# A change to a kernel

A Trainium2 kernel in Tile for eight cores. Each change is traced through the code before it is run; then its result is given, and at the end why.

## The inputs

From the reference program:

~~~python
D_MODEL = 2048
BATCH = 1
SEQ = 256
DEPTH = 2
N_MEM = 256
EPS = 1e-6
N_EVEN = (DEPTH + 1) // 2
N_ODD = DEPTH // 2
SB_HEADS = 4
SB_HEAD_DIM = 256
SB_WIDTH = SB_HEADS * SB_HEAD_DIM
SB_BLOCK = 128
SB_MASK_VALUE = -1e4
POOL_WINDOWS = (2, 4, 8, 16)
POOL_GROUPS = len(POOL_WINDOWS)
POOL_WIDTH = D_MODEL - SB_WIDTH
POOL_GROUP_DIM = POOL_WIDTH // POOL_GROUPS
EVEN_IN = 3 * SB_WIDTH + POOL_WIDTH
GLA_HEADS = 4
GLA_KEY_DIM = D_MODEL // 2
GLA_VAL_DIM = D_MODEL
GLA_HK = GLA_KEY_DIM // GLA_HEADS
GLA_HV = GLA_VAL_DIM // GLA_HEADS
GLA_GATE_RANK = 16
GLA_GATE_NORMALIZER = 16.0
GLA_CHUNK = 64
ODD_IN = 2 * GLA_KEY_DIM + 2 * GLA_VAL_DIM + GLA_GATE_RANK
X_HEADS = 4
X_HEAD_DIM = D_MODEL // X_HEADS
D_FF = -(-8 * D_MODEL // (3 * 256)) * 256
kernel_name = "stickbreak_pool_gla_hybrid_trunk"
F32 = jnp.float32
_drawn_inputs = setup_float32
def setup_float32(seed: int = 0) -> dict:
    key = jax.random.key(0)
    ks = jax.random.split(key, 20)
    def nrm(k, shape, fan_in):
        return jax.random.normal(k, shape, F32) * (fan_in ** -0.5)
    D = D_MODEL
    return {
        "x": jax.random.normal(ks[0], (BATCH, SEQ, D), F32),
        "mem": jax.random.normal(ks[1], (BATCH, N_MEM, D), F32),
        "norms": 1.0 + 0.1 * jax.random.normal(ks[2], (DEPTH, 6, D), F32),
        "mem_norm": 1.0 + 0.1 * jax.random.normal(ks[3], (D,), F32),
        "even_w_in": nrm(ks[4], (N_EVEN, D, EVEN_IN), D),
        "pool_w": nrm(ks[5], (N_EVEN, POOL_GROUPS, POOL_GROUP_DIM, POOL_GROUP_DIM), POOL_GROUP_DIM),
        "pool_scale": 1.0 + 0.1 * jax.random.normal(ks[6], (N_EVEN, POOL_WIDTH), F32),
        "even_w_out": nrm(ks[7], (N_EVEN, D, D), D),
        "odd_w_in": nrm(ks[8], (N_ODD, D, ODD_IN), D),
        "gla_gate_w": nrm(ks[9], (N_ODD, GLA_GATE_RANK, GLA_KEY_DIM), GLA_GATE_RANK),
        "gla_gate_b": 0.1 * jax.random.normal(ks[10], (N_ODD, GLA_KEY_DIM), F32),
        "gla_gnorm": 1.0 + 0.1 * jax.random.normal(ks[11], (N_ODD, GLA_HV), F32),
        "odd_w_out": nrm(ks[12], (N_ODD, GLA_VAL_DIM, D), GLA_VAL_DIM),
        "xattn_wq": nrm(ks[13], (DEPTH, D, D), D),
        "xattn_wk": nrm(ks[14], (DEPTH, D, D), D),
        "xattn_wv": nrm(ks[15], (DEPTH, D, D), D),
        "xattn_wo": nrm(ks[16], (DEPTH, D, D), D),
        "ffn_w_gate": nrm(ks[17], (DEPTH, D, D_FF), D),
        "ffn_w_up": nrm(ks[18], (DEPTH, D, D_FF), D),
        "ffn_w_down": nrm(ks[19], (DEPTH, D_FF, D), D_FF),
    }
def setup_float32(seed=0):
    import zlib
    import numpy as np
    out = dict(_drawn_inputs(seed))
    spreads = {}
    factors = {}
    for name, (base, spread) in spreads.items():
        noise = np.random.default_rng([zlib.crc32(name.encode()), seed]).standard_normal(out[name].shape)
        drawn = base * np.exp(spread * noise) if base else spread * noise
        out[name] = __import__('jax').numpy.asarray(drawn.astype(out[name].dtype))
    for name, factor in factors.items():
        out[name] = (out[name] * factor).astype(out[name].dtype)
    return out
def setup_inputs():
    return {k: jnp.asarray(v).astype(jnp.bfloat16) for k, v in setup_float32(0).items()}
~~~

## The kernel

This version passes the check below.

~~~python
import numpy as np
import concourse.bass as bass
from concourse import mybir
from concourse.replica_groups import get_cc_xor_peer_info
ALL = ("core_a", "core_b", "hbm")
BF = mybir.dt.bfloat16
F32 = mybir.dt.float32
ACTF = mybir.ActivationFunctionType
OP = mybir.AluOpType
ET = mybir.EngineType
D = 2048
EPS = 1e-6
GROUPS = [list(range(8))]
NEG = -1e4
NSLOT = 14
AHEAD = 0.6
WARM = 0.5
SET = "natural_log_exp_and_others"
BIG = 3e38
def input_shard_spec():
    col = (None, None, ALL)
    return {
        "x": col,
        "mem": col,
        "norms": col,
        "mem_norm": (ALL,),
        "even_w_out": col,
        "odd_w_out": col,
        "gla_gate_w": col,
        "gla_gate_b": (None, ALL),
        "gla_gnorm": (None, "hbm"),
        "pool_w": (None, ("core_a", "core_b"), None, None),
        "pool_scale": (None, ("core_a", "core_b")),
        "xattn_wq": col,
        "xattn_wk": col,
        "xattn_wv": col,
        "xattn_wo": col,
        "ffn_w_gate": col,
        "ffn_w_up": col,
        "ffn_w_down": (None, ALL, None),
    }
def _core_table():
    t = np.zeros((8, 128, 2 + 384), np.float32)
    q = np.arange(256)[None, :]
    k = np.arange(256)[:, None]
    for c in range(8):
        s = c % 2
        w = (2, 4, 8, 16)[c // 2]
        band = np.where((k <= q) & (k > q - w), 1.0 / np.minimum(q + 1, w), 0.0) - (k == q)
        t[c, :, 0] = 1 - s
        t[c, :, 1] = s
        t[c, :, 2:130] = s * band[:128, :128]
        t[c, :, 130:258] = s * band[:128, 128:]
        t[c, :, 258:386] = s * band[128:, 128:]
    return t
def Y(lat=0.0, *need, bulk=False):
    return lat, need, bulk
def kernel(tc, ins, outs):
    Kernel(tc, ins, outs).run()
class Kernel:
    def __init__(self, tc, ins, outs):
        self.tc, self.nc, self.ins, self.out = tc, tc.nc, ins, outs[0]
    def bc(self, dst, src, pattern, kind="repeat"):
        sem = self.sems.pop(0)
        inc = self.cc.remote_dma_broadcast_einops(dst, src, remote_sem=sem, **{kind: pattern})
        self.cc.wait_inc(sem, inc, acquire=[dst])
    def p2p(self, dst_of, src, acquire, own=False):
        sem, done = self.sems.pop(0), self.sems.pop(0)
        n = 32 if own else 16
        for arm in self.tc.SwitchCoreId([ET.Pool], n=128):
            par = arm.logical & 1
            p = get_cc_xor_peer_info(arm.logical, 1)
            self.cc.remote_dma(dst_of(par), src, remote_sem=sem, local_sem=done, pid=p.peer_pid, routing_id=p.peer_routing_id, dma_engine_mask=p.peer_dma_mask)
            if own:
                self.cc.remote_dma(dst_of(par), src, remote_sem=sem, local_sem=done, pid=arm.pa.pnc, routing_id=arm.pa.rid, dma_engine_mask=0xFFFF)
        self.cc.wait_inc(sem, n, acquire=acquire)
        self.sent.append((done, n, src))
        if len(self.sent) > 2:
            self.settle()
    def settle(self):
        done, n, src = self.sent.pop(0)
        self.cc.wait_inc(done, n, acquire_for_writing=[src], block_collective=True)
    def bank(self):
        return self.pacc.tile([128, 512], F32, name="acc", tag="acc")
    def small(self, shape, dt=F32):
        return self.psm.tile(shape, dt, name="psm", tag="psm")
    SHARED = {(256, F32): ("f1", 8), (256, BF): ("b1", 6), (128, F32): ("fh", 6)}
    OWN = {"gr", "hsrc0", "hsrc1", "ssrc0", "ssrc1", "gss0", "gss1", "kt", "vt"}
    def wt(self, shape, name, dt=BF, bufs=2):
        n = int(np.prod(shape[1:]))
        own = name in self.OWN or (n, dt) not in self.SHARED or shape[0] != 128
        if own:
            return self.wk.tile(shape, dt, name=name, tag=name, bufs=bufs)
        tag, nb = self.SHARED[(n, dt)]
        return self.wk.tile(shape, dt, name=name, tag=tag, bufs=nb)
    def rep_b(self, ap, n):
        return ap.unsqueeze(1).to_broadcast([128, n, ap.shape[-1]])
    def mm(self, out, lhsT, rhs, start, stop):
        n = int(np.prod(rhs.shape[1:]))
        self.clock += n * (0.00208 if rhs.dtype == F32 else 0.00052)
        return self.nc.tensor.matmul(out, lhsT, rhs, start=start, stop=stop, skip_group_check=True)
    def run(self):
        tc, nc = self.tc, self.nc
        with (
            tc.sbuf_pool(name="const", bufs=1) as self.cp,
            tc.sbuf_pool(name="wts", bufs=1) as self.wp,
            tc.sbuf_pool(name="work", bufs=2) as self.wk,
            tc.tile_pool(name="pacc", bufs=4, space=bass.MemoryType.PSUM) as self.pacc,
            tc.tile_pool(name="psm", bufs=4, space=bass.MemoryType.PSUM) as self.psm,
        ):
            self.buffers()
            with tc.collective(replica_groups=GROUPS, shared_outs=[b[:] for b in self.shared], sems=84) as self.cc:
                self.sems = list(self.cc.sems)
                with tc.manual_schedule(engines={ET.PE, ET.Activation, ET.DVE, ET.Pool, ET.SP}):
                    self.body()
    def buffers(self):
        cp = self.cp
        self.shared = []
        def sh(shape, name, dt=BF):
            t = cp.tile(shape, dt, name=name)
            self.shared.append(t)
            return t
        self.hG = [sh([128, 8, 2, 128], f"hG{t}") for t in range(2)]
        self.oG = [sh([128, 8, 2, 128], f"oG{t}") for t in range(2)]
        flat = [o[:].rearrange("p r j f -> p (r j f)") for o in self.oG]
        self.rG = [[f[:, 1024 * j:1024 * j + 1024].rearrange("p (r f) -> p r f", r=8) for j in range(2)] for f in flat]
        self.mG = sh([128, 8, 2, 256], "mG")
        self.stG = [[sh([8, 128], f"stG{t}{g}", F32) for g in range(2)] for t in range(2)]
        self.stM = sh([8, 256], "stM", F32)
        self.qk = [sh([128, 2, 2, 128], f"qk{t}") for t in range(2)]
        self.xS = [sh([128, 256], f"xS{t}", F32) for t in range(2)]
        self.gS = [sh([128, (t + 1) * 128], f"gS{t}", F32) for t in range(2)]
        self.oS = [sh([1, 128], f"oS{t}", F32) for t in range(2)]
        self.stgen = [0, 0]
        self.cur_h = self.hG
    def consts(self):
        nc, cp, ins = self.nc, self.cp, self.ins
        g = nc.gpsimd
        self.ident = cp.tile([128, 128], BF, name="ident")
        g.memset(self.ident[:], 1.0)
        g.affine_select(out=self.ident[:], in_=self.ident[:], pattern=[[-1, 128]], compare_op=OP.is_equal, fill=0.0, base=0, channel_multiplier=1)
        self.ones_c = cp.tile([128, 1], BF, name="ones_c")
        g.memset(self.ones_c[:], 1.0)
        self.ones8 = cp.tile([8, 128], F32, name="ones8")
        g.memset(self.ones8[:], 1.0 / D)
        self.ones1 = cp.tile([1, 128], F32, name="ones1")
        g.memset(self.ones1[:], 1.0 / 512)
        self.eps = cp.tile([128, 1], F32, name="eps")
        g.memset(self.eps[:], EPS)
        self.onesf = cp.tile([128, 128], F32, name="onesf")
        g.memset(self.onesf[:], 1.0)
        self.tri = cp.tile([128, 128], F32, name="tri")
        g.affine_select(out=self.tri[:], in_=self.onesf[:], pattern=[[-1, 128]], compare_op=OP.is_ge, fill=0.0, base=0, channel_multiplier=1)
        self.cap = cp.tile([128, 256], F32, name="cap")
        g.memset(self.cap[:], BIG)
        g.affine_select(out=self.cap[:, 128:256], in_=self.cap[:, 128:256], pattern=[[1, 128]], compare_op=OP.is_gt, fill=NEG, base=0, channel_multiplier=-1)
        self.caus = cp.tile([128, 256], F32, name="caus")
        g.memset(self.caus[:], 1.0)
        g.affine_select(out=self.caus[:, 128:256], in_=self.caus[:, 128:256], pattern=[[1, 128]], compare_op=OP.is_ge, fill=0.0, base=0, channel_multiplier=-1)
        self.rst = cp.tile([128, 128], F32, name="rst")
        g.memset(self.rst[:], 1.0)
        g.memset(self.rst[:, 0:1], 0.0)
        g.memset(self.rst[:, 64:65], 0.0)
    def load_small(self):
        nc, cp, ins = self.nc, self.cp, self.ins
        pid = nc.sync.partition_id()
        self.pid = pid
        self.dmas = []
        self.sent = []
        self.arrive = {}
        self.loaded = 0.0
        self.xin = cp.tile([128, 2, 256], BF, name="xin")
        nc.sync.dma_start(out=self.xin[:], in_=ins["x"][0].rearrange("(t p) c -> p t c", p=128))
        rows = cp.tile([38, 128], BF, name="rows")
        nc.scalar.dma_start(out=rows[0:24, :], in_=ins["norms"].rearrange("l i (j p) -> (l i j) p", p=128))
        nc.scalar.dma_start(out=rows[24:26, :], in_=ins["mem_norm"].rearrange("(j p) -> j p", p=128))
        nc.scalar.dma_start(out=rows[26:28, :], in_=ins["gla_gnorm"].rearrange("o (j p) -> (o j) p", p=128))
        nc.sync.dma_start(out=rows[28:29, :], in_=ins["gla_gate_b"][:, :])
        nc.sync.dma_start(out=rows[29:31, :], in_=ins["pool_scale"].rearrange("o (j p) -> (o j) p", p=128))
        self.rows = rows
        self.memin = cp.tile([128, 2, 256], BF, name="memin")
        nc.sync.dma_start(out=self.memin[:], in_=ins["mem"][0].rearrange("(t p) c -> p t c", p=128))
        table = nc.inline_tensor(_core_table())
        self.ctab = cp.tile([128, 386], F32, name="ctab")
        nc.sync.dma_start(out=self.ctab[:], in_=table[bass.ds(pid, 1), :, :].rearrange("o p f -> (o p) f"))
    def slot(self, name):
        return self.wp.tile([128, 2048], BF, name=name, tag="w", bufs=NSLOT)
    def wdma(self, out, in_):
        d = self.nc.sync.dma_start(out=out, in_=in_)
        mb = int(np.prod(out.shape)) * 2 / 2**20
        left = AHEAD
        for prev, pmb in reversed(self.dmas):
            left -= pmb
            if left < 0:
                info = mybir.DependencyInfo(mybir.DependencyClass.Sync, mybir.DependencyReason.DATA)
                self.tc.add_manual_dep(d.ins, prev.ins.name, info, reason="few loads in flight")
                break
        self.dmas.append((d, mb))
        self.loaded += mb
    def eta(self):
        return 4.0 + 3.9 * self.loaded
    def load_w(self, name, src, n=256):
        per = 2048 // n
        res = []
        v = src.rearrange("(j p) c -> p j c", p=128)
        for i in range(16 // per):
            t = self.slot(f"{name}_{i}")[:].rearrange("p (j c) -> p j c", c=n)
            self.wdma(t, v[:, i * per:(i + 1) * per, :])
            res.append(t)
        self.arrive[name] = self.eta()
        return lambda k: res[k // per][:, k % per, :]
    def load_in0(self):
        off = (self.pid % 2) * 1024 + (self.pid // 2) * 256
        src = self.ins["even_w_in"][0]
        wa, self.win0v = [self.load_w(f"win0{i}", src[:, bass.ds(off + 2048 * i, 256)]) for i in range(2)]
        self.win0 = lambda k, c: wa(k)[:, 128 * c:128 * c + 128]
    def load_in1(self):
        nc, pid = self.nc, self.pid
        src = self.ins["odd_w_in"][0]
        self.w1a = self.cp.tile([128, 16, 16], BF, name="w1a")
        self.wdma(self.w1a[:], src[:, 6144:6160].rearrange("(j p) c -> p j c", p=128))
        self.gw = self.cp.tile([16, 128], BF, name="gw")
        nc.sync.dma_start(out=self.gw[:], in_=self.ins["gla_gate_w"][0])
        self.w1k = self.load_w("w1k", src[:, bass.ds(pid * 128 + 1024, 128)], 128)
        self.w1q = self.load_w("w1q", src[:, bass.ds(pid * 128, 128)], 128)
        self.w1v = self.load_w("w1v", src[:, bass.ds(pid * 256 + 2048, 256)])
        self.w1r = self.load_w("w1r", src[:, bass.ds(pid * 256 + 4096, 256)])
    def xw(self, which, l):
        return self.load_w(f"w{which}{l}", self.ins["xattn_w" + which][l])
    def load_up(self, l):
        nc, ins = self.nc, self.ins
        gs = []
        for i in range(8):
            t = self.wp.tile([128, 2, 1408], BF, name=f"wgu{i}", tag="gu", bufs=8)
            rs = slice(256 * i, 256 * i + 256)
            self.wdma(t[:, :, 0:704], ins["ffn_w_gate"][l, rs, :].rearrange("(j p) c -> p j c", p=128))
            self.wdma(t[:, :, 704:1408], ins["ffn_w_up"][l, rs, :].rearrange("(j p) c -> p j c", p=128))
            gs.append(t)
            self.arrive[f"gu{l}{i}"] = self.eta()
        return gs
    def load_down(self, l):
        nc, ins = self.nc, self.ins
        wd = []
        for i in range(6):
            t = self.slot(f"wd{i}")
            if i == 0:
                self.wdma(t[64:128, :], ins["ffn_w_down"][l, 0:64, :])
                self.wdma(t[0:64, :], ins["ffn_w_down"][l, 0:64, :])
            else:
                self.wdma(t[:], ins["ffn_w_down"][l, 128 * i - 64:128 * i + 64, :])
            wd.append(t)
        self.arrive[f"wd{l}"] = self.eta()
        return wd
    def prologue(self):
        nc, cp = self.nc, self.cp
        nc.scalar.preload_act_table_set(SET)
        pc = self.small([128, 38], BF)
        nc.tensor.transpose(pc[:, 0:31], self.rows[0:31, :], self.ident[0:31, 0:31])
        self.cols = cp.tile([128, 38], F32, name="cols")
        nc.vector.tensor_copy(out=self.cols[:, 0:31], in_=pc[:, 0:31])
    def prep_pool(self):
        nc, cp = self.nc, self.cp
        m0, m1 = self.ctab[:, 0:1], self.ctab[:, 1:2]
        self.poolw = cp.tile([128, 2, 256], BF, name="poolw")
        for a in range(2):
            nc.vector.tensor_scalar(out=self.poolw[:, a, :], in0=self.pw[:, a, :], scalar1=m1, scalar2=None, op0=OP.mult)
            ps = self.poolw[:, a, 128 * a:128 * a + 128]
            nc.vector.scalar_tensor_tensor(out=ps, in0=self.ident[:], scalar=m0, in1=ps, op0=OP.mult, op1=OP.add)
        self.oscale = cp.tile([128, 2], F32, name="oscale")
        nc.vector.tensor_scalar(out=self.oscale[:], in0=self.cols[:, 29:31], scalar1=m1, scalar2=m0, op0=OP.mult, op1=OP.add)
    def gcol(self, l, i, j):
        k = (l * 6 + i) * 2 + j
        return self.cols[:, k:k + 1]
    def stat_send(self, src_sq, dst, n=128, J=2):
        nc = self.nc
        row = self.small([1, n])
        for j in range(J):
            self.mm(row[:], self.ones_c[:], src_sq[:, j, :], j == 0, j == J - 1)
        rs = self.wt([1, n], f"srow{n}", F32, 2 if n == 128 else 1)
        nc.vector.tensor_copy(out=rs[:], in_=row[:])
        self.bc(dst, rs[:], "R p f -> S (R p) f")
    def rstd(self, psum, n, name, bufs=2):
        nc = self.nc
        r = self.wt([128, n], name, F32, bufs)
        nc.scalar.activation(out=r[:], in_=psum, func=ACTF.Ln, bias=self.eps[:])
        nc.scalar.activation(out=r[:], in_=r[:], func=ACTF.Exp, scale=-0.5)
        return r
    def rep_stat(self, st, n, name, bufs=2):
        ps = self.small([128, n])
        self.mm(ps[:], self.ones8[:], st, True, True)
        return self.rstd(ps[:], n, name, bufs=bufs)
    def col_stat(self, st, name):
        ps = self.small([128, 1])
        self.mm(ps[:], st, self.ones8[:, 0:1], True, True)
        return self.rstd(ps[:], 1, name)
    def next_st(self, t):
        g = self.stgen[t] % 2
        self.stgen[t] += 1
        return self.stG[t][g]
    def send_h(self, t, h):
        self.bc(self.hG[t][:], h, "R p j f -> S p R j f")
    def start_x(self, t):
        nc = self.nc
        ps = self.small([128, 2, 128], BF)
        for j in range(2):
            nc.tensor.transpose(ps[:, j, :], self.xin[:, t, 128 * j:128 * j + 128], self.ident[:])
        xs = self.cp.tile([128, 2, 128], F32, name=f"xs{t}")
        h = self.wt([128, 2, 128], f"hsrc{t}")
        for j in range(2):
            nc.vector.tensor_scalar(out=h[:, j, :], in0=ps[:, j, :], scalar1=self.gcol(0, 0, j), scalar2=None, op0=OP.mult)
        self.send_h(t, h[:])
        sq = self.wt([128, 2, 128], "sq")
        nc.scalar.activation(out=sq[:], in_=ps[:], func=ACTF.Square)
        nc.vector.tensor_copy(out=xs[:], in_=ps[:])
        self.xs[t] = xs
        st = self.next_st(t)
        self.cur_st[t] = st
        return lambda: self.stat_send(sq, st[:])
    def hk(self, t, k):
        return self.hG[t][:, k // 2, k % 2, :]
    def start_mem(self):
        nc = self.nc
        mt, sq = [self.wt([128, 8, 128], f"a2a{j}", bufs=1)[:, 0:4, :].rearrange("p (j h) f -> p j (h f)", j=2) for j in range(2)]
        for t in range(2):
            ps = self.small([128, 2, 128], BF)
            for j in range(2):
                nc.tensor.transpose(ps[:, j, :], self.memin[:, t, 128 * j:128 * j + 128], self.ident[:])
            nc.scalar.activation(out=sq[:, :, 128 * t:128 * t + 128], in_=ps[:], func=ACTF.Square)
            for j in range(2):
                nc.vector.tensor_scalar(out=mt[:, j, 128 * t:128 * t + 128], in0=ps[:, j, :], scalar1=self.cols[:, 24 + j:25 + j], scalar2=None, op0=OP.mult)
        self.bc(self.mG[:], mt, "R p j f -> S p R j f")
        self.stat_send(sq, self.stM[:], n=256)
    def mem_stat(self):
        nc = self.nc
        ps = self.small([128, 256])
        self.mm(ps[:], self.ones8[:], self.stM[:], True, True)
        self.rsm = self.cp.tile([128, 256], F32, name="rsm")
        nc.scalar.activation(out=self.rsm[:], in_=ps[:], func=ACTF.Ln, bias=self.eps[:])
        nc.scalar.activation(out=self.rsm[:], in_=self.rsm[:], func=ACTF.Exp, scale=-0.5)
        pc = self.small([128, 2])
        for i in range(2):
            self.mm(pc[:, i:i + 1], self.stM[:, 128 * i:128 * i + 128], self.ones8[:, 0:1], True, True)
        self.rsmc = self.cp.tile([128, 2], F32, name="rsmc")
        nc.scalar.activation(out=self.rsmc[:], in_=pc[:], func=ACTF.Ln, bias=self.eps[:])
        nc.scalar.activation(out=self.rsmc[:], in_=self.rsmc[:], func=ACTF.Exp, scale=-0.5)
    def filler(self):
        nc = self.nc
        yield Y(8.0)
        for l in range(2):
            w = self.W[f"wk{l}"]
            ps = self.bank()
            for c in range(2):
                for q in range(2):
                    yield Y(0, f"wk{l}", bulk=True)
                    for k in range(8 * q, 8 * q + 8):
                        self.mm(ps[:, 256 * c:256 * c + 256], w(k)[:, 128 * c:128 * c + 128], self.mG[:, k // 2, k % 2, :], k == 0, k == 15)
            if l == 0:
                self.mem_stat()
            kt = self.wt([128, 2, 256], "kt", bufs=2)
            nc.vector.tensor_tensor(out=kt[:], in0=ps[:].rearrange("p (c m) -> p c m", c=2), in1=self.rep_b(self.rsm[:], 2), op=OP.mult)
            self.kT[l] = kt
            self.event(f"kT{l}", 0.8)
            w = self.W[f"wv{l}"]
            ps = self.bank()
            for c in range(2):
                for q in range(2):
                    yield Y(0, f"wv{l}", bulk=True)
                    for k in range(8 * q, 8 * q + 8):
                        self.mm(ps[:, 256 * c:256 * c + 256], self.mG[:, k // 2, k % 2, 128 * c:128 * c + 128], w(k), k == 0, k == 15)
            v = self.wt([128, 2, 256], "vt", bufs=2)
            for c in range(2):
                nc.vector.tensor_scalar(out=v[:, c, :], in0=ps[:, 256 * c:256 * c + 256], scalar1=self.rsmc[:, c:c + 1], scalar2=None, op0=OP.mult)
            self.vm[l] = v
            self.event(f"vm{l}", 0.8)
    def finish(self, t, y, l, i, nxt):
        nc = self.nc
        xs = self.xs[t]
        sq = self.wt([128, 2, 128], "sq")
        nc.scalar.activation(out=sq[:], in_=y, func=ACTF.Square)
        yg = self.wt([128, 2, 128], "yg", F32)
        for j in range(2):
            nc.scalar.activation(out=yg[:, j, :], in_=y[:, j, :], func=ACTF.Copy, scale=self.gcol(l, i, j))
        yield Y(0.55)
        st = self.next_st(t)
        self.stat_send(sq, st[:])
        yield Y(1.7)
        rs = self.rep_stat(st[:], 128, "rsf")
        nc.vector.tensor_tensor(out=yg[:], in0=yg[:], in1=self.rep_b(rs[:], 2), op=OP.mult)
        if nxt is not None:
            nc.vector.tensor_tensor(out=xs[:], in0=xs[:], in1=yg[:], op=OP.add)
            h = self.wt([128, 2, 128], f"hsrc{t}")
            nc.vector.tensor_scalar(out=h[:, 0, :], in0=xs[:, 0, :], scalar1=self.gcol(*nxt, 0), scalar2=None, op0=OP.mult)
            nc.scalar.activation(out=h[:, 1, :], in_=xs[:, 1, :], func=ACTF.Copy, scale=self.gcol(*nxt, 1))
            self.send_h(t, h[:])
            sq2 = self.wt([128, 2, 128], "sq")
            nc.scalar.activation(out=sq2[:], in_=xs[:], func=ACTF.Square)
            yield Y(2.4)
            st2 = self.next_st(t)
            self.stat_send(sq2, st2[:])
            self.cur_st[t] = st2
            yield Y(1.3)
        else:
            o = self.wt([128, 2, 128], "obf")
            nc.vector.tensor_tensor(out=o[:], in0=xs[:], in1=yg[:], op=OP.add)
            yield Y(1.6)
            ps = self.small([128, 256], BF)
            for j in range(2):
                nc.tensor.transpose(ps[:, 128 * j:128 * j + 128], o[:, j, :], self.ident[:])
            ob = self.wt([128, 256], "ob")
            nc.vector.tensor_copy(out=ob[:], in_=ps[:])
            self.bc(self.oG[t][:], ob[:].rearrange("p (j f) -> p j f", j=2), "R p j f -> S p R j f")
            nc.sync.dma_start(out=self.out[0, 128 * t:128 * t + 128, :], in_=self.oG[t][:].rearrange("p r j f -> p (r j f)"))
    def send_o(self, t, o):
        self.bc(self.oG[t][:], o[:], "R p j f -> S p R j f")
    def out_proj(self, t, w):
        ps = self.small([128, 2, 128])
        for c in range(2):
            for k in range(16):
                self.mm(ps[:, c, :], w(k)[:, 128 * c:128 * c + 128], self.oG[t][:, k // 2, k % 2, :], k == 0, k == 15)
        return ps[:]
    def even(self, t):
        nc = self.nc
        yield Y(2.0, "win00", "win01")
        st = self.cur_st[t]
        ps = self.small([128, 2, 128])
        for c in range(2):
            for k in range(16):
                self.mm(ps[:, c, :], self.win0(k, c), self.hk(t, k), k == 0, k == 15)
        rs = self.rep_stat(st[:], 128, "rsp")
        A = self.cp.tile([128, 2, 128], BF, name=f"A{t}")
        nc.vector.tensor_tensor(out=A[:], in0=ps[:], in1=self.rep_b(rs[:], 2), op=OP.mult)
        self.p2p(lambda par: self.qk[t][:, par, :, :], A[:], [self.qk[t][:]], own=True)
        self.event(f"qk{t}", 2.2)
        if t == 0:
            self.prep_pool()
        yield Y(0)
        pv = self.small([128, 2, 128])
        for c in range(2):
            for k in range(16):
                self.mm(pv[:, c, :], self.win0v(k)[:, 128 * c:128 * c + 128], self.hk(t, k), k == 0, k == 15)
        vb = self.wt([128, 2, 128], "vb")
        nc.vector.tensor_tensor(out=vb[:], in0=pv[:], in1=self.rep_b(rs[:], 2), op=OP.mult)
        yield Y(0.6)
        pu = self.small([128, 256])
        for a in range(2):
            self.mm(pu[:], vb[:, a, :], self.poolw[:, a, :], a == 0, a == 1)
        V = self.cp.tile([128, 256], BF, name=f"V{t}")
        nc.scalar.activation(out=V[:], in_=pu[:], func=ACTF.Copy)
        self.Vt[t] = V
        yield Y(0, "qk0", f"qk{t}")
        nb = t + 1
        W = 128 * nb
        pz = self.small([128, 256])
        for b in range(nb):
            for j in range(2):
                self.mm(pz[:, 128 * b:128 * b + 128], self.qk[b][:, 1, j, :], self.qk[t][:, 0, j, :], j == 0, j == 1)
        cap = self.cap[:, 128 * (2 - nb):256]
        z = self.wt([128, 256], "z", F32)
        nc.vector.scalar_tensor_tensor(out=z[:, 0:W], in0=pz[:, 0:W], scalar=1.0 / 16, in1=cap, op0=OP.mult, op1=OP.min)
        az = self.wt([128, 256], "az", F32)
        nc.scalar.activation(out=az[:, 0:W], in_=z[:, 0:W], func=ACTF.Abs)
        nc.scalar.activation(out=az[:, 0:W], in_=az[:, 0:W], func=ACTF.Exp, scale=-1.0)
        nc.scalar.activation(out=az[:, 0:W], in_=az[:, 0:W], func=ACTF.Ln, bias=1.0)
        sp = self.wt([128, 256], "sp", F32)
        nc.vector.scalar_tensor_tensor(out=sp[:, 0:W], in0=z[:, 0:W], scalar=0.0, in1=az[:, 0:W], op0=OP.max, op1=OP.add)
        yield Y(2.4)
        pf = self.small([128, 256])
        for b in range(nb):
            o = pf[:, 128 * b:128 * b + 128]
            last = b == nb - 1
            self.mm(o, self.tri[:], sp[:, 128 * b:128 * b + 128], True, last)
            if not last:
                self.mm(o, self.onesf[:], sp[:, 128:256], False, True)
        nc.vector.tensor_tensor(out=z[:, 0:W], in0=z[:, 0:W], in1=pf[:, 0:W], op=OP.subtract)
        w = self.wt([128, 256], "w", F32)
        nc.scalar.activation(out=w[:, 0:W], in_=z[:, 0:W], func=ACTF.Exp)
        wb = self.wt([128, 256], "wb")
        nc.vector.scalar_tensor_tensor(
            out=wb[:, 0:W], in0=w[:, 0:W], scalar=self.ctab[:, 0:1], in1=self.ctab[:, 2 + 128 * t:2 + 128 * t + W], op0=OP.mult, op1=OP.add)
        yield Y(1.4)
        po = self.small([128, 2, 128])
        for j in range(2):
            for b in range(nb):
                self.mm(po[:, j, :], self.Vt[b][:, 128 * j:128 * j + 128], wb[:, 128 * b:128 * b + 128], b == 0, b == nb - 1)
        o = self.wt([128, 2, 128], "osrc")
        nc.vector.tensor_scalar(out=o[:, 0, :], in0=po[:, 0, :], scalar1=self.oscale[:, 0:1], scalar2=None, op0=OP.mult)
        nc.scalar.activation(out=o[:, 1, :], in_=po[:, 1, :], func=ACTF.Copy, scale=self.oscale[:, 1:2])
        self.send_o(t, o)
        yield Y(2.8, "wout0")
        def w0(k):
            r, j = k // 2, k % 2
            return self.W["wout0"](r + j if r % 2 == 0 else 8 + r - 1 + j)
        y = self.out_proj(t, w0)
        yield from self.finish(t, y, 0, 1, (0, 2))
    def xattn(self, t, l):
        nc = self.nc
        yield Y(0, f"wq{l}", f"kT{l}")
        wq = self.W[f"wq{l}"]
        ps = self.small([128, 2, 128])
        for c in range(2):
            for k in range(16):
                self.mm(ps[:, c, :], wq(k)[:, 128 * c:128 * c + 128], self.hk(t, k), k == 0, k == 15)
        rs = self.rep_stat(self.cur_st[t][:], 128, "rsp")
        q = self.wt([128, 2, 128], "q")
        nc.vector.scalar_tensor_tensor(out=q[:], in0=ps[:], scalar=512.0 ** -0.5, in1=self.rep_b(rs[:], 2), op0=OP.mult, op1=OP.mult)
        yield Y(1.2)
        s = self.small([128, 256])
        for c in range(2):
            self.mm(s[:], q[:, c, :], self.kT[l][:, c, :], c == 0, c == 1)
        ssrc = self.wt([128, 256], f"ssrc{t}", F32, 1)
        nc.vector.tensor_copy(out=ssrc[:], in_=s[:])
        self.p2p(lambda par: self.xS[t][:], ssrc[:], [self.xS[t][:]])
        yield Y(1.6)
        ssum = self.wt([128, 256], "ssum", F32)
        nc.vector.tensor_tensor(out=ssum[:], in0=ssrc[:], in1=self.xS[t][:], op=OP.add)
        nm = self.wt([128, 1], "nm", F32)
        nc.vector.tensor_reduce(out=nm[:], in_=ssum[:], axis=mybir.AxisListType.X, op=OP.max, negate=True)
        den = self.wt([128, 1], "den", F32)
        p = self.wt([128, 256], "p", F32)
        nc.scalar.activation(out=p[:], in_=ssum[:], func=ACTF.Exp, bias=nm[:], accum_out=den[:])
        nc.vector.reciprocal(out=den[:], in_=den[:])
        pb = self.wt([128, 256], "pb")
        nc.vector.tensor_scalar(out=pb[:], in0=p[:], scalar1=den[:], scalar2=None, op0=OP.mult)
        yield Y(2.2, f"vm{l}")
        pt = self.small([128, 256], BF)
        for j in range(2):
            nc.tensor.transpose(pt[:, 128 * j:128 * j + 128], pb[:, 128 * j:128 * j + 128], self.ident[:])
        pT = self.wt([128, 2, 128], "pT")
        nc.vector.tensor_copy(out=pT[:], in_=pt[:].rearrange("p (j f) -> p j f", j=2))
        yield Y(0.5)
        po = self.small([128, 2, 128])
        for c in range(2):
            for b in range(2):
                self.mm(po[:, c, :], self.vm[l][:, b, 128 * c:128 * c + 128], pT[:, b, :], b == 0, b == 1)
        o = self.wt([128, 2, 128], "osrc")
        nc.vector.tensor_copy(out=o[:], in_=po[:])
        self.send_o(t, o)
        yield Y(2.4, f"wo{l}")
        y = self.out_proj(t, self.W[f"wo{l}"])
        yield from self.finish(t, y, l, 3, (l, 4))
    def ffn(self, t, l):
        nc = self.nc
        yield Y(0, f"gu{l}0", *([f"up{l}"] if t else []))
        wg, wd = self.W[f"gu{l}"], self.W[f"wd{l}"]
        rs = self.rep_stat(self.cur_st[t][:], 128, "rsff")
        banks = [self.bank() for _ in range(3)]
        for jg in range(8):
            if jg:
                yield Y(0, f"gu{l}{jg}", bulk=True)
            for m in range(11):
                for jj in range(2):
                    j = 2 * jg + jj
                    self.mm(banks[m // 4][:, 128 * (m % 4):128 * (m % 4) + 128], wg[jg][:, jj, 128 * m:128 * m + 128], self.hk(t, j), j == 0 and m % 4 == 0, j == 15)
        T = self.wt([128, 6, 128], "ffT", F32, 1)
        V = self.wt([128, 6, 128], "ffV", F32, 1)
        S = self.wt([128, 6, 128], "ffS", BF, 1)
        act = self.wt([128, 6, 128], "act")
        v = [b[:].rearrange("p (s q) -> p s q", s=4) for b in banks]
        self.event(f"up{l}", 2.0)
        nc.vector.memset(S[0:64, 0, :], 0.0)
        nc.vector.tensor_tensor(out=T[:, 0:4, :], in0=v[0], in1=self.rep_b(rs[:], 4), op=OP.mult)
        nc.vector.tensor_tensor(out=T[:, 4:6, :], in0=v[1][:, 0:2, :], in1=self.rep_b(rs[:], 2), op=OP.mult)
        nc.scalar.activation(out=S[64:128, 0:4, :], in_=T[0:64, 0:4, :], func=ACTF.Silu)
        nc.scalar.activation(out=S[0:64, 1:5, :], in_=T[64:128, 0:4, :], func=ACTF.Silu)
        nc.scalar.activation(out=S[64:128, 4:6, :], in_=T[0:64, 4:6, :], func=ACTF.Silu)
        nc.scalar.activation(out=S[0:64, 5, :], in_=T[64:128, 4, :], func=ACTF.Silu)
        nc.scalar.preload_act_table_set(SET)
        nc.vector.tensor_tensor(out=V[:, 0:3, :], in0=v[1][:, 1:4, :], in1=self.rep_b(rs[:], 3), op=OP.mult)
        nc.vector.tensor_tensor(out=V[:, 3:6, :], in0=v[2][:, 0:3, :], in1=self.rep_b(rs[:], 3), op=OP.mult)
        nc.vector.tensor_tensor(out=act[:, 0:4, :], in0=V[:, 0:4, :], in1=S[:, 0:4, :], op=OP.mult)
        nc.vector.tensor_tensor(out=act[:, 4:6, :], in0=V[:, 4:6, :], in1=S[:, 4:6, :], op=OP.mult)
        yield Y(4.5, f"wd{l}")
        for j in range(2):
            src = self.wt([128, 8, 128], f"a2a{j}", bufs=1)
            for half in range(2):
                ps = self.small([128, 512])
                for s in range(4):
                    ct = 2 * (4 * half + s) + j
                    for k in range(6):
                        self.mm(ps[:, 128 * s:128 * s + 128], wd[k][:, 128 * ct:128 * ct + 128], act[:, k, :], k == 0, k == 5)
                dst = src[:, 4 * half:4 * half + 4, :]
                pv = ps[:].rearrange("p (s q) -> p s q", s=4)
                if half == 0:
                    nc.scalar.activation(out=dst, in_=pv, func=ACTF.Copy)
                    yield Y(0, bulk=True)
                else:
                    nc.vector.tensor_copy(out=dst, in_=pv)
            self.bc(self.rG[t][j], src[:], "R p S f -> S p R f", kind="rearrange")
            if j == 0:
                yield Y(0, bulk=True)
        yield Y(2.6)
        ps = self.small([128, 2, 128])
        for j in range(2):
            for r in range(8):
                self.mm(ps[:, j, :], self.ident[:], self.rG[t][j][:, r, :], r == 0, r == 7)
        yield from self.finish(t, ps[:], l, 5, (1, 0) if l == 0 else None)
    def odd(self, t):
        nc = self.nc
        yield Y(0, "w1k", "w1q")
        st = self.cur_st[t]
        pa = self.small([16, 128])
        for k in range(16):
            self.mm(pa[:], self.w1a[:, k, :], self.hk(t, k), k == 0, k == 15)
        rs = self.rep_stat(st[:], 128, "rsp")
        rs1 = self.col_stat(st[:], "rs1")
        a = self.wt([16, 128], "ga")
        nc.vector.tensor_tensor(out=a[:], in0=pa[:], in1=rs[0:16, :], op=OP.mult)
        pqk = self.small([128, 2, 128])
        for i, w in enumerate((self.w1k, self.w1q)):
            for k in range(16):
                self.mm(pqk[:, i, :], w(k), self.hk(t, k), k == 0, k == 15)
        pg = self.small([128, 128])
        self.mm(pg[:], self.gw[:], a[:], True, True)
        u = self.wt([128, 128], "gu", F32)
        nc.vector.tensor_scalar(out=u[:], in0=pg[:], scalar1=self.cols[:, 28:29], scalar2=-1.0, op0=OP.add, op1=OP.mult)
        e = self.wt([128, 128], "ge", F32)
        nc.scalar.activation(out=e[:], in_=u[:], func=ACTF.Abs)
        nc.scalar.activation(out=e[:], in_=e[:], func=ACTF.Exp, scale=-1.0)
        nc.scalar.activation(out=e[:], in_=e[:], func=ACTF.Ln, bias=1.0)
        qk = self.wt([128, 2, 128], "gqk", F32)
        nc.vector.tensor_tensor(out=qk[:], in0=pqk[:], in1=self.rep_b(rs[:], 2), op=OP.mult)
        kk, qq = qk[:, 0, :], qk[:, 1, :]
        nc.vector.scalar_tensor_tensor(out=u[:], in0=u[:], scalar=0.0, in1=e[:], op0=OP.max, op1=OP.add)
        nc.vector.tensor_scalar(out=u[:], in0=u[:], scalar1=-1.0 / 16, scalar2=None, op0=OP.mult)
        b = self.wt([128, 128], "gb", F32)
        nc.vector.tensor_tensor_scan(out=b[:], data0=self.rst[:], data1=u[:], initial=0.0, op0=OP.mult, op1=OP.add)
        bn = b[:].rearrange("p (n l) -> p n l", n=2)
        d = self.wt([128, 2, 128], "gd", F32)
        nc.vector.tensor_tensor(out=d[:, 0, :].rearrange("p (n l) -> p n l", n=2), in0=bn, in1=bn[:, :, 32:33].to_broadcast([128, 2, 64]), op=OP.subtract)
        nc.vector.tensor_tensor(out=d[:, 1, :].rearrange("p (n l) -> p n l", n=2), in0=bn, in1=bn[:, :, 63:64].to_broadcast([128, 2, 64]), op=OP.subtract)
        E = self.wt([128, 4, 128], "gE", F32, 1)
        nc.scalar.activation(out=E[:, 0, :], in_=d[:, 0, :], func=ACTF.Exp)
        nc.scalar.activation(out=E[:, 1, :], in_=d[:, 0, :], func=ACTF.Exp, scale=-1.0)
        nc.scalar.activation(out=E[:, 2, :], in_=b[:], func=ACTF.Exp)
        nc.scalar.activation(out=E[:, 3, :], in_=d[:, 1, :], func=ACTF.Exp, scale=-1.0)
        G = {}
        for nm, src, i in (("qi", qq, 0), ("ki", kk, 1), ("qx", qq, 2), ("ks", kk, 3)):
            o = self.wt([128, 128], "g" + nm + str(t), bufs=1)
            if nm[0] == "q":
                nc.vector.scalar_tensor_tensor(out=o[:], in0=src, scalar=1.0 / 16, in1=E[:, i, :], op0=OP.mult, op1=OP.mult)
            else:
                nc.vector.tensor_tensor(out=o[:], in0=src, in1=E[:, i, :], op=OP.mult)
            G[nm] = o
        dec = self.wt([128, 2], f"gdec{t}", F32, 1)
        nc.scalar.activation(out=dec[:], in_=b[:].rearrange("p (n l) -> p n l", n=2)[:, :, 63], func=ACTF.Exp)
        G["dec"] = dec
        self.gla[t] = G
        if t == 1:
            P = self.gla[0]
            kc = self.wt([128, 128], "gkc", bufs=1)
            nc.vector.tensor_scalar(out=kc[:, 0:64], in0=P["ks"][:, 0:64], scalar1=P["dec"][:, 1:2], scalar2=None, op0=OP.mult)
            nc.vector.tensor_copy(out=kc[:, 64:128], in_=P["ks"][:, 64:128])
            qc = self.wt([128, 128], "gqc", bufs=1)
            nc.vector.tensor_copy(out=qc[:, 0:64], in_=G["qx"][:, 0:64])
            nc.vector.tensor_scalar(out=qc[:, 64:128], in0=G["qx"][:, 64:128], scalar1=dec[:, 0:1], scalar2=None, op0=OP.mult)
        start = self.clock
        yield Y(0, "w1v", bulk=True)
        pv = self.small([128, 256])
        for k in range(16):
            self.mm(pv[:], self.hk(t, k), self.w1v(k), k == 0, k == 15)
        V = self.cp.tile([128, 256], BF, name=f"gv{t}")
        nc.vector.tensor_scalar(out=V[:], in0=pv[:], scalar1=rs1[:], scalar2=None, op0=OP.mult)
        G["v"] = V
        yield Y(0, "w1r", bulk=True)
        pr = self.small([128, 2, 128])
        for c in range(2):
            for k in range(16):
                self.mm(pr[:, c, :], self.w1r(k)[:, 128 * c:128 * c + 128], self.hk(t, k), k == 0, k == 15)
        yield Y(max(0.0, start + 6.5 - self.clock))
        ps = self.small([128, 256])
        o0 = 128 * t
        self.mm(ps[0:64, o0:o0 + 64], G["ki"][:, 0:64], G["qi"][:, 0:64], True, True)
        self.mm(ps[0:64, o0 + 64:o0 + 128], G["ks"][:, 0:64], G["qx"][:, 64:128], True, True)
        self.mm(ps[64:128, o0 + 64:o0 + 128], G["ki"][:, 64:128], G["qi"][:, 64:128], True, True)
        if t == 1:
            self.mm(ps[:, 0:128], kc[:], qc[:], True, True)
        ss = self.wt([128, 256], f"gss{t}", F32, 1)
        nc.gpsimd.memset(ss[64:128, o0:o0 + 64], 0.0)
        if t == 1:
            nc.vector.tensor_copy(out=ss[:, 0:128], in_=ps[:, 0:128])
        nc.vector.tensor_copy(out=ss[0:64, o0:o0 + 128], in_=ps[0:64, o0:o0 + 128])
        nc.vector.tensor_copy(out=ss[64:128, o0 + 64:o0 + 128], in_=ps[64:128, o0 + 64:o0 + 128])
        W = 128 * (t + 1)
        self.p2p(lambda par: self.gS[t][:], ss[:, 0:W], [self.gS[t][:]])
        r = self.wt([128, 2, 128], "gr", F32)
        nc.vector.tensor_tensor(out=r[:], in0=pr[:], in1=self.rep_b(rs[:], 2), op=OP.mult)
        sg = self.wt([128, 2, 128], "gsg", F32)
        nc.scalar.activation(out=sg[:], in_=r[:], func=ACTF.Exp, scale=-1.0)
        nc.scalar.activation(out=sg[:], in_=sg[:], func=ACTF.Ln, bias=1.0)
        nc.scalar.activation(out=sg[:], in_=sg[:], func=ACTF.Exp, scale=-1.0)
        for c in range(2):
            nc.vector.scalar_tensor_tensor(out=r[:, c, :], in0=r[:, c, :], scalar=self.cols[:, 26 + c:27 + c], in1=sg[:, c, :], op0=OP.mult, op1=OP.mult)
        yield Y(2.0)
        sm = self.wt([128, 256], "gsm", F32)
        nc.vector.tensor_tensor(out=sm[:, 0:W], in0=ss[:, 0:W], in1=self.gS[t][:], op=OP.add)
        sb = self.wt([128, 256], "gsb")
        nc.vector.tensor_tensor(out=sb[:, 0:W], in0=sm[:, 0:W], in1=self.caus[:, 256 - W:256], op=OP.mult)
        yield Y(0.8)
        po = self.small([128, 2, 128])
        for c in range(2):
            for i in range(t + 1):
                self.mm(po[:, c, :], self.gla[i]["v"][:, 128 * c:128 * c + 128], sb[:, 128 * i:128 * i + 128], i == 0, i == t)
        sq = self.wt([128, 2, 128], "sq")
        nc.scalar.activation(out=sq[:], in_=po[:], func=ACTF.Square)
        og = self.wt([128, 2, 128], "og", F32)
        yield Y(0.6)
        row = self.small([1, 128])
        for j in range(2):
            self.mm(row[:], self.ones_c[:], sq[:, j, :], j == 0, j == 1)
        rw = self.wt([1, 128], f"orow{t}", F32, 1)
        nc.vector.tensor_copy(out=rw[:], in_=row[:])
        self.p2p(lambda par: self.oS[t][:], rw[:], [self.oS[t][:]])
        nc.vector.tensor_tensor(out=og[:], in0=po[:], in1=r[:], op=OP.mult)
        yield Y(1.6)
        rep = self.small([128, 128])
        self.mm(rep[:], self.ones1[:], rw[:], True, False)
        self.mm(rep[:], self.ones1[:], self.oS[t][:], False, True)
        rso = self.rstd(rep[:], 128, "rso")
        o = self.wt([128, 2, 128], "osrc")
        nc.vector.tensor_tensor(out=o[:], in0=og[:], in1=self.rep_b(rso[:], 2), op=OP.mult)
        self.send_o(t, o)
        yield Y(3.2, "wout1")
        y = self.out_proj(t, self.W["wout1"])
        yield from self.finish(t, y, 1, 1, (1, 2))
    def half(self, t):
        for l in range(2):
            yield from (self.even(t), self.odd(t))[l]
            yield from self.xattn(t, l)
            yield from self.ffn(t, l)
    def event(self, name, lat):
        self.arrive[name] = self.clock + lat
    def keep_warm(self, gap):
        n = int((gap - 0.4) * WARM / 0.07)
        if n <= 0:
            return
        ps = self.small([128, 512])
        for i in range(n):
            self.nc.tensor.matmul(ps[:, 0:128], self.ident[:], self.ident[:], start=True, stop=True, skip_group_check=True)
    def drive(self, streams):
        inf = float("inf")
        live = []
        for g in streams:
            live.append([g, 0.0, (), False])
        for s in live:
            lat, s[2], s[3] = next(s[0])
            s[1] = self.clock + lat
        while live:
            best = None
            for n, s in enumerate(live):
                start = max([self.clock, s[1]] + [self.arrive.get(d, inf) for d in s[2]])
                key = (max(start - self.clock - 0.25, 0.0), s[3], n)
                if best is None or key < best[0]:
                    best = (key, s, start)
            _, s, start = best
            assert start < inf, "a stream waits for nothing"
            self.keep_warm(start - self.clock)
            self.clock = start
            try:
                lat, s[2], s[3] = next(s[0])
                s[1] = self.clock + lat
            except StopIteration:
                live.remove(s)
    def body(self):
        self.xs, self.cur_st, self.gla, self.kT, self.vm, self.Vt, self.W = {}, {}, {}, {}, {}, {}, {}
        self.clock = 5.0
        self.load_small()
        self.consts()
        W = self.W
        self.load_in0()
        self.pw = self.cp.tile([128, 2, 256], BF, name="pw")
        self.wdma(self.pw[:], self.ins["pool_w"][0, 0].rearrange("(a p) d -> p a d", p=128))
        W["wk0"], W["wv0"] = self.xw("k", 0), self.xw("v", 0)
        W["wout0"] = self.load_w("wout0", self.ins["even_w_out"][0])
        W["wq0"], W["wo0"] = self.xw("q", 0), self.xw("o", 0)
        W["gu0"] = self.load_up(0)
        W["wk1"], W["wv1"] = self.xw("k", 1), self.xw("v", 1)
        W["wd0"] = self.load_down(0)
        self.load_in1()
        W["wout1"] = self.load_w("wout1", self.ins["odd_w_out"][0])
        W["gu1"] = self.load_up(1)
        W["wq1"], W["wo1"] = self.xw("q", 1), self.xw("o", 1)
        W["wd1"] = self.load_down(1)
        self.prologue()
        a = self.start_x(0)
        a()
        b = self.start_x(1)
        b()
        self.start_mem()
        self.drive([self.half(0), self.half(1), self.filler()])
        while self.sent:
            self.settle()
~~~

## The check

Each version is built for the chip and then run in the instruction-level simulator with its race detector on. The run must end, and the outputs must be finite and agree with the reference within bounds. A version can fail by a data race, a semaphore race, a deadlock, NaN or inf, wrong values, a read of memory that it has not written, or a refusal by the build. The simulator fills memory that was never written with NaN and refuses most reads of bytes that still belong to an earlier tile. Tile gives a tile its slot at its first write; tiles of one tag take their slots in the order in which the code first writes them, while other ready work may be reordered; a deadlock over slots is found when the kernel is built.

## Change 1, to the kernel above

~~~diff
--- before.py
+++ after.py
@@ -60,12 +60,16 @@
 class Kernel:
     def __init__(self, tc, ins, outs):
         self.tc, self.nc, self.ins, self.out = tc, tc.nc, ins, outs[0]
-    def bc(self, dst, src, pattern, kind="repeat"):
-        sem = self.sems.pop(0)
-        inc = self.cc.remote_dma_broadcast_einops(dst, src, remote_sem=sem, **{kind: pattern})
+    def free(self, key):
+        while any(e[3] == key for e in self.sent):
+            self.settle()
+    def bc(self, dst, src, pattern, kind="repeat", key=None):
+        sem, done = self.sems.pop(0), self.local()
+        inc = self.cc.remote_dma_broadcast_einops(dst, src, remote_sem=sem, local_sem=done, **{kind: pattern})
         self.cc.wait_inc(sem, inc, acquire=[dst])
+        self.sent.append((done, self.nc.gpsimd.remote_dma_broadcast_local_sem_inc, src, key))
     def p2p(self, dst_of, src, acquire, own=False):
-        sem, done = self.sems.pop(0), self.sems.pop(0)
+        sem, done = self.sems.pop(0), self.local()
         n = 32 if own else 16
         for arm in self.tc.SwitchCoreId([ET.Pool], n=128):
             par = arm.logical & 1
@@ -74,18 +78,21 @@
             if own:
                 self.cc.remote_dma(dst_of(par), src, remote_sem=sem, local_sem=done, pid=arm.pa.pnc, routing_id=arm.pa.rid, dma_engine_mask=0xFFFF)
         self.cc.wait_inc(sem, n, acquire=acquire)
-        self.sent.append((done, n, src))
-        if len(self.sent) > 2:
+        self.sent.append((done, n, src, None))
+    def local(self):
+        if len(self.sent) == len(self.locals):
             self.settle()
+        self.turn = (self.turn + 1) % len(self.locals)
+        return self.locals[self.turn]
     def settle(self):
-        done, n, src = self.sent.pop(0)
+        done, n, src, _ = self.sent.pop(0)
         self.cc.wait_inc(done, n, acquire_for_writing=[src], block_collective=True)
     def bank(self):
         return self.pacc.tile([128, 512], F32, name="acc", tag="acc")
     def small(self, shape, dt=F32):
         return self.psm.tile(shape, dt, name="psm", tag="psm")
     SHARED = {(256, F32): ("f1", 8), (256, BF): ("b1", 6), (128, F32): ("fh", 6)}
-    OWN = {"gr", "hsrc0", "hsrc1", "ssrc0", "ssrc1", "gss0", "gss1", "kt", "vt"}
+    OWN = {"gr", "hsrc0", "hsrc1", "ssrc0", "ssrc1", "gss0", "gss1", "kt", "vt", "osrc"}
     def wt(self, shape, name, dt=BF, bufs=2):
         n = int(np.prod(shape[1:]))
         own = name in self.OWN or (n, dt) not in self.SHARED or shape[0] != 128
@@ -109,8 +116,10 @@
             tc.tile_pool(name="psm", bufs=4, space=bass.MemoryType.PSUM) as self.psm,
         ):
             self.buffers()
-            with tc.collective(replica_groups=GROUPS, shared_outs=[b[:] for b in self.shared], sems=84) as self.cc:
+            with tc.collective(replica_groups=GROUPS, shared_outs=[b[:] for b in self.shared], sems=72) as self.cc:
                 self.sems = list(self.cc.sems)
+                self.locals = [self.sems.pop() for _ in range(5)]
+                self.sent, self.turn = [], 0
                 with tc.manual_schedule(engines={ET.PE, ET.Activation, ET.DVE, ET.Pool, ET.SP}):
                     self.body()
     def buffers(self):
@@ -166,7 +175,6 @@
         pid = nc.sync.partition_id()
         self.pid = pid
         self.dmas = []
-        self.sent = []
         self.arrive = {}
         self.loaded = 0.0
         self.xin = cp.tile([128, 2, 256], BF, name="xin")
@@ -205,7 +213,9 @@
         v = src.rearrange("(j p) c -> p j c", p=128)
         for i in range(16 // per):
             t = self.slot(f"{name}_{i}")[:].rearrange("p (j c) -> p j c", c=n)
-            self.wdma(t, v[:, i * per:(i + 1) * per, :])
+            for h in range(2):
+                a = per * h // 2
+                self.wdma(t[:, a:a + per // 2, :], v[:, i * per + a:i * per + a + per // 2, :])
             res.append(t)
         self.arrive[name] = self.eta()
         return lambda k: res[k // per][:, k % per, :]
@@ -247,7 +257,8 @@
                 self.wdma(t[64:128, :], ins["ffn_w_down"][l, 0:64, :])
                 self.wdma(t[0:64, :], ins["ffn_w_down"][l, 0:64, :])
             else:
-                self.wdma(t[:], ins["ffn_w_down"][l, 128 * i - 64:128 * i + 64, :])
+                for h in range(2):
+                    self.wdma(t[64 * h:64 * h + 64, :], ins["ffn_w_down"][l, 128 * i - 64 + 64 * h:128 * i + 64 * h, :])
             wd.append(t)
         self.arrive[f"wd{l}"] = self.eta()
         return wd
@@ -276,7 +287,7 @@
         row = self.small([1, n])
         for j in range(J):
             self.mm(row[:], self.ones_c[:], src_sq[:, j, :], j == 0, j == J - 1)
-        rs = self.wt([1, n], f"srow{n}", F32, 2 if n == 128 else 1)
+        rs = self.wt([1, n], f"srow{n}", F32, 4 if n == 128 else 1)
         nc.vector.tensor_copy(out=rs[:], in_=row[:])
         self.bc(dst, rs[:], "R p f -> S (R p) f")
     def rstd(self, psum, n, name, bufs=2):
@@ -571,6 +582,7 @@
         nc.vector.tensor_tensor(out=act[:, 4:6, :], in0=V[:, 4:6, :], in1=S[:, 4:6, :], op=OP.mult)
         yield Y(4.5, f"wd{l}")
         for j in range(2):
+            self.free(f"a2a{j}")
             src = self.wt([128, 8, 128], f"a2a{j}", bufs=1)
             for half in range(2):
                 ps = self.small([128, 512])
@@ -585,7 +597,7 @@
                     yield Y(0, bulk=True)
                 else:
                     nc.vector.tensor_copy(out=dst, in_=pv)
-            self.bc(self.rG[t][j], src[:], "R p S f -> S p R f", kind="rearrange")
+            self.bc(self.rG[t][j], src[:], "R p S f -> S p R f", kind="rearrange", key=f"a2a{j}")
             if j == 0:
                 yield Y(0, bulk=True)
         yield Y(2.6)
~~~

### Trace

**Step 1. The hunks.**
1. `free(key)` is new. `bc` takes `done = self.local()`, passes it as `local_sem`, and appends an entry to `sent`.
2. `p2p` takes its `done` from `local()`. `sent` entries become 4-tuples. `local()` settles one entry when `sent` is full, then rotates `turn`.
3. `osrc` enters `OWN`: it leaves tag `b1` (6 slots) for its own tag with 2 slots.
4. `sems` goes from 84 to 72; five are popped off the end as `locals`; `sent` and `turn` start there.
5. `self.sent = []` leaves `load_small`.
6. `load_w` loads each slot in two halves along j.
7. `load_down` loads each slot i>0 in two 64-partition halves.
8. `srow128` goes from 2 to 4 slots.
9. `ffn` calls `self.free(f"a2a{j}")` before its tile and sends with that key.

**Step 2. Are 72 semaphores enough?** Each send pops one remote semaphore.
- `start_x` sends twice per half (4), and `start_mem` twice (6 so far).
- Per half: `even` is 1 p2p, 1 `send_o` and 3 in `finish`, so 5. `xattn` is 5. `ffn` at l=0 is 2+3=5. `odd` is 2 p2p, `send_o` and 3, so 6. `xattn` is 5. `ffn` at l=1 is 2 plus one stat and the output, so 4.
- That gives 30 per half, 60 for two, 66 in all.

With `locals`, 71 of 72 are used. `pop()` takes from the end and `pop(0)` from the front, so the two sets stay disjoint.

**Step 3. Can a local semaphore carry two sends at once?** `turn` starts at 0, so the uses run locals[1], [2], [3], [4], [0], [1]. Before the sixth send `len(self.sent) == 5`, so `settle()` pops the oldest entry, on locals[1], and `turn` then comes to 1. `free` also pops only from the front, so live entries are always consecutive in the rotation and at most five. `local()` runs before the append in `bc` and `p2p`, and outside the `SwitchCoreId` arms. The own-copy p2p puts two sends on one semaphore, and its single wait is for 32, the sum.

Is the reuse ordered after the wait? `settle` passes `block_collective=True`, and the next send on that semaphore comes later in the same collective stream. The body of `wait_inc` is not printed; its use on a reused semaphore needs it to count onward from the earlier total. The printed lines show no second increment ahead of the wait.

**Step 4. The amount waited for in `bc`.** The entry waits for `remote_dma_broadcast_local_sem_inc`, a builder attribute not printed. Both the "repeat" and the "rearrange" kinds use it. Whether it equals the real increment for both cannot be read here.

**Step 5. Slots against late settles.** The settle names `src` in `acquire_for_writing`, so it is an accessor of the source tile, and the slot is free only after it. Entry k is settled at the latest in the `local()` of send k+5. A tile that takes over the slot of k, with no other send between its first write and its own send, is therefore safe when its own send is at least 5 sends after k: the settle then stands ahead of that send on Pool and does not depend on the new write. At distance 4 or less there would be a cycle. Each tag in turn:
- `srow128`, 4 slots: stat k and stat k+4 have three stats between them, so one other send suffices. In one stream a stat is always followed by `send_h`, a p2p, `send_o` or an a2a send before its next stat. Two streams can put at most two stats in a row, so five in a row cannot occur. Closed.
- `osrc`, 2 slots, both streams: in one stream, `send_o` is followed by y-stat, h, x-stat and the p2p of `xattn` before the next `send_o`, a distance of at least 5. Of any three consecutive `osrc` sends two belong to one stream, so the first and third are at least 5 apart.
- `hsrc{t}`, 2 slots per half: h, x-stat, p2p, `send_o`, y-stat, h is already 5 for neighbours, and 2 slots need only every second one. After `ffn`'s input h: x-stat, two a2a sends, y-stat, h is 5 as well.
- `ssrc{t}` has one slot and is sent once per layer, with a whole `ffn` between. `gss{t}` and `orow{t}` are used once per half. `A` lies in the const pool.
- `ob` stays in `b1` with 6 slots. After the `ob` of half 0 only `sq`, `obf` and `ob` of half 1 can follow, since half 1's `ffn` starts behind the `up1` event. Three tiles in six slots leave no cycle, and the closing `while self.sent` settles the entry.

**Step 6. The a2a tags, one slot each.** `start_mem` sends `mt`, an `a2a0` tile, with key None, so `free("a2a0")` would not see it. Before the first `ffn` both `even` and `xattn` of that half have sent 10 times, so the entry left the queue long before. Half 1's tile in the same layer calls `free` first, which settles half 0's send before the write.

Could half 1 reach `free` between half 0's first write and its `bc`, at the `yield Y(0, bulk=True)`? Then the key would be absent and one slot would have two open tiles. Half 1's up phase begins only after `up{l}`, and costs 8 x 22 x 128 x 0.00052 = 11.7 us, plus 4.5 us before its a2a. Half 0 needs 4.5 us and four parts of 1.6 us. The remaining opening is a late `wd`. By `eta`, `wd0` comes near 72 us and `gu0` ends near 53; with the attention latencies ahead of it, half 0's up phase runs to roughly 67, so half 1 arrives after 80. The hunks change no yield, and halving loads keeps the `loaded` sums, so `drive` chooses in the same order as before.

**Step 7. Can blocking Pool on local completion form a ring over cores?** Send k+5 waits for send k. Send k needs its source written, and the arrivals behind that write come from sends that precede send k in every core's identical order. Pool's `memset` of `ss` has its own slot and waits on nothing later. No ring appears.

**Step 8. The split loads.** For n=256, per=8: halves cover j 0:4 and 4:8 of `t`, from `i*8+0` and `i*8+4`. For n=128, per=16: 0:8 and 8:16. `load_down` with i=1: partitions 0:64 from rows 64:128, and 64:128 from 128:192, the same rows as before. For i=5 the end is 704. Every byte is written, and each half is its own tracked write ahead of the matmuls. In `wdma`, pieces of 0.25 MiB take `left` through 0.35, 0.10, -0.15, so the dependence falls on the third earlier load, always backward.

**Step 9. Space.** Growth is 1 KiB for `osrc` and 1 KiB for two `srow128` rows. A sum: weights 102400, shared 34304, other constants about 18000, work about 51700, so about 206400 of the roughly 208 KiB (212992) that the Trainium skill's SBUF page leaves. The margin is above 6 KiB.

**Step 10. Forecast.** No printed line yields a fault. The riskiest new access is the reuse of a source slot and a local semaphore after only five sends; it is closed by `if len(self.sent) == len(self.locals): self.settle()` with `block_collective=True`, and by `self.free(f"a2a{j}")` for the one-slot tags. What remains is the unseen increment for "rearrange", where a mismatch would hang or race. A pass is expected.

Verdict before the run: it passes the check (chance of passing: 77 in 100).

### Result

The version passed the check.

## Why change 1 passed

A near version deadlocked:

~~~text
concourse.bass_interp.DeadlockException: Deadlock detected!
Tile a2a1_5130 (needed by I-5156, InstActivation from kernel.py::592) is waiting for a slot of tag 'a2a1' (without tag= or offset=, a tile's tag is its name) of pool 'work' (bufs=1); all of that tag's slots are held by a2a1_4733.
If the tiles on a line above must be live at the same time, raise bufs= for their tag or give some of them another tag.
Core 0, ins I-5184, InstRemoteDMABroadcastHostgenTriggerAnt from kernel.py::65 deadlocked waiting for instruction I-5156, InstActivation from kernel.py::592 to complete in instruction I-5184
[cut]
~~~

From that version to this one:

~~~diff
--- before.py
+++ after.py
@@ -61,9 +61,12 @@
     def __init__(self, tc, ins, outs):
         self.tc, self.nc, self.ins, self.out = tc, tc.nc, ins, outs[0]
-    def bc(self, dst, src, pattern, kind="repeat"):
+    def free(self, key):
+        while any(e[3] == key for e in self.sent):
+            self.settle()
+    def bc(self, dst, src, pattern, kind="repeat", key=None):
         sem, done = self.sems.pop(0), self.local()
         inc = self.cc.remote_dma_broadcast_einops(dst, src, remote_sem=sem, local_sem=done, **{kind: pattern})
         self.cc.wait_inc(sem, inc, acquire=[dst])
-        self.sent.append((done, self.nc.gpsimd.remote_dma_broadcast_local_sem_inc, src))
+        self.sent.append((done, self.nc.gpsimd.remote_dma_broadcast_local_sem_inc, src, key))
     def p2p(self, dst_of, src, acquire, own=False):
         sem, done = self.sems.pop(0), self.local()
@@ -76,5 +79,5 @@
                 self.cc.remote_dma(dst_of(par), src, remote_sem=sem, local_sem=done, pid=arm.pa.pnc, routing_id=arm.pa.rid, dma_engine_mask=0xFFFF)
         self.cc.wait_inc(sem, n, acquire=acquire)
-        self.sent.append((done, n, src))
+        self.sent.append((done, n, src, None))
     def local(self):
         if len(self.sent) == len(self.locals):
@@ -83,5 +86,5 @@
         return self.locals[self.turn]
     def settle(self):
-        done, n, src = self.sent.pop(0)
+        done, n, src, _ = self.sent.pop(0)
         self.cc.wait_inc(done, n, acquire_for_writing=[src], block_collective=True)
     def bank(self):
@@ -580,4 +583,5 @@
         yield Y(4.5, f"wd{l}")
         for j in range(2):
+            self.free(f"a2a{j}")
             src = self.wt([128, 8, 128], f"a2a{j}", bufs=1)
             for half in range(2):
@@ -594,5 +598,5 @@
                 else:
                     nc.vector.tensor_copy(out=dst, in_=pv)
-            self.bc(self.rG[t][j], src[:], "R p S f -> S p R f", kind="rearrange")
+            self.bc(self.rG[t][j], src[:], "R p S f -> S p R f", kind="rearrange", key=f"a2a{j}")
             if j == 0:
                 yield Y(0, bulk=True)
~~~

The riskiest place is the one-slot tag `a2a{j}`. A source is released only after its settle, because the settle names it in `acquire_for_writing`. Without `free`, `local()` settles send k no later than send k+5, and that settle is on Pool with `block_collective=True`. If a new tile of the tag is sent fewer than five sends after the old one, its send stands on Pool ahead of the settle that would free its slot.

The last layer can be that close: after half 0's `a2a1` come its stat, its output, half 1's `a2a0`, then half 1's `a2a1`, the fourth send.

`self.free(f"a2a{j}")` runs before the tile's first write. It drains the queue through the entry carrying that key, so the Pool wait precedes the new send and does not depend on the new write.

The near version lacks `free` and `key`. Its message shows `a2a1_5130` waiting for the slot held by `a2a1_4733`, and the broadcast trigger I-5184 waiting for the write I-5156. The message does not name halves or layer; the pairing of half 0 with half 1 is read from the order of the code. In the order given above `a2a0` to `a2a0` would be four sends as well and would stick first. That the message names `a2a1` points to one more send between half 0's two, which the printed lines do not show. The rule comes from the code and the message, together with the fact that `wait_inc` holds this collective's later sends with `block_collective=True`.

On a chip. No chip run of this version is shown, and a pass in the simulator leaves that open.

The trace in hindsight. The forecast was right. Step 6 decided it, with step 5's rule of five sends. The trace did not count the short distance itself: from `a2a1` to `a2a1` it can be four sends in the last layer, which is what makes `free` necessary.



Step 4 rested on an unseen attribute, and step 3 on the unprinted `wait_inc`; the pass settles both for this build. Step 5's `ob` item rests on a guess: the `up1` event delays half 1's `ffn` but does not show that half 1's `xattn` had ended. Step 6's times are estimates. Step 9's "about 18000" and "about 51700" were not added up; the build accepted the space.

To carry over. When send-completion waits are deferred through a fixed-length queue, count for each source tag the sends between two tiles that share a slot; if the new tile's send can come fewer sends after the old one than the queue is long, the old entry must be settled ahead of that send, as `free` does before the new tile's first write.
